# A change to a kernel

A Trainium2 kernel in Tile. Each change is traced through the code before it is run; then its result is given, and at the end why.

## The inputs

From the reference program:

~~~python
D_MODEL = 1024
BATCH = 1
SEQ = 256
DEPTH = 2
N_EVEN = (DEPTH + 1) // 2
N_ODD = DEPTH // 2
D_FF = 2816
RMS_EPS = 1e-6
MIX_WIDTH = D_MODEL
GMLP_WIDTH = MIX_WIDTH // 2
GMLP_GROUPS = 4
GMLP_GROUP_DIM = GMLP_WIDTH // GMLP_GROUPS
GMLP_CHUNK = 128
MOBA_WIDTH = MIX_WIDTH - GMLP_WIDTH
MOBA_HEAD_DIM = 128
MOBA_HEADS = MOBA_WIDTH // MOBA_HEAD_DIM
MOBA_BLOCK = 256
MOBA_TOPK = 3
MOBA_Q_CHUNK = 64
ROPE_THETA = 500000.0
ROT_DIM = MOBA_HEAD_DIM // 4
HYB_IN_WIDTH = 2 * GMLP_WIDTH + 3 * MOBA_WIDTH
CONV_WIDTH = 3
CONV_DIM = D_MODEL
NEG_INF = -1e30
kernel_name = 'hybrid_gmlp_moba_shortconv_macaron'
_drawn_inputs = setup_inputs
def setup_inputs(seed: int = 0) -> dict:
    key = jax.random.key(seed)
    ks = jax.random.split(key, 16)
    def nrm(k, shape, fan_in):
        return jax.random.normal(k, shape, jnp.float32) * (fan_in ** -0.5)
    def gain(k, shape):
        return 1.0 + 0.02 * jax.random.normal(k, shape, jnp.float32)
    return {
        'x': jax.random.normal(ks[0], (BATCH, SEQ, D_MODEL), jnp.float32),
        'positions': jnp.broadcast_to(jnp.arange(SEQ, dtype=jnp.int32)[None, :], (BATCH, SEQ)),
        'ffn_norm': gain(ks[1], (DEPTH, 2, D_MODEL)),
        'ffn_w_gate': nrm(ks[2], (DEPTH, 2, D_MODEL, D_FF), D_MODEL),
        'ffn_w_up': nrm(ks[3], (DEPTH, 2, D_MODEL, D_FF), D_MODEL),
        'ffn_w_down': nrm(ks[4], (DEPTH, 2, D_FF, D_MODEL), D_FF),
        'mix_norm': gain(ks[5], (DEPTH, D_MODEL)),
        'hyb_w_in': nrm(ks[6], (N_EVEN, D_MODEL, HYB_IN_WIDTH), D_MODEL),
        'gmlp_v_norm': gain(ks[7], (N_EVEN, GMLP_WIDTH)),
        'gmlp_w_s': nrm(ks[8], (N_EVEN, GMLP_GROUPS, GMLP_CHUNK, GMLP_CHUNK), GMLP_CHUNK),
        'gmlp_b_s': 1.0 + 0.1 * jax.random.normal(ks[9], (N_EVEN, GMLP_GROUPS, GMLP_CHUNK), jnp.float32),
        'hyb_w_out': nrm(ks[10], (N_EVEN, MIX_WIDTH, D_MODEL), MIX_WIDTH),
        'conv_w_in': nrm(ks[11], (N_ODD, D_MODEL, 3 * CONV_DIM), D_MODEL),
        'conv_w': nrm(ks[12], (N_ODD, CONV_WIDTH, CONV_DIM), CONV_WIDTH),
        'conv_w_out': nrm(ks[13], (N_ODD, CONV_DIM, D_MODEL), CONV_DIM),
        'final_norm': gain(ks[14], (D_MODEL,)),
    }
def setup_inputs(seed=0):
    import zlib
    import numpy as np
    out = dict(_drawn_inputs(seed))
    spreads = {}
    factors = {'ffn_norm': 2.903, 'gmlp_v_norm': 24.603, 'final_norm': 8.257, 'gmlp_b_s': 3.157}
    for name, (base, spread) in spreads.items():
        noise = np.random.default_rng([zlib.crc32(name.encode()), seed]).standard_normal(out[name].shape)
        drawn = base * np.exp(spread * noise) if base else spread * noise
        out[name] = jnp.asarray(drawn.astype(out[name].dtype))
    for name, factor in factors.items():
        out[name] = (out[name] * factor).astype(out[name].dtype)
    return out
~~~

## The kernel

This version passes the check below. Parts that the changes do not touch are left out, as marked.

~~~python
import math
from contextlib import ExitStack
import numpy as np
import concourse.bass as bass
import concourse.tile as tile
from concourse import mybir
from concourse._compat import with_exitstack
F32 = mybir.dt.float32
FR = mybir.dt.float32r
I32 = mybir.dt.int32
AF = mybir.ActivationFunctionType
ALU = mybir.AluOpType
AX = mybir.AxisListType
PSUM = bass.MemoryType.PSUM
P = 128
S = 256
NT = S // P
D = 1024
KB = D // P
FF = 2816
FB = FF // P
EPS = 1e-6
H = 4
# ... lines 24 to 74 stand in the diff
    def next(self, later=False):
        i = self.used
        self.used += 1
        if not later:
            self.catch_up()
        parts = self.parts.pop(i)
        return parts["whi"], parts["wlo"]
@with_exitstack
def block_kernel(ctx: ExitStack, tc: tile.TileContext, a, out):
    nc = tc.nc
    const = ctx.enter_context(tc.tile_pool(name="const", bufs=1))
    wpool = ctx.enter_context(tc.tile_pool(name="w", bufs=1))
# ... lines 87 to 136 stand in the diff
                            pattern=[[-1, P]], channel_multiplier=1)
    ones = const.tile([P, P], F32, name="ones")
    nc.vector.memset(ones, 1.0)
    causal = const.tile([P, NT * P], F32, name="causal")
# ... lines 141 to 143 left out
    warm = const.tile([P, 1], F32, name="warm")
    gains = {}
    def gain_rows(dma, sources):
        rows = act.tile([P, P], F32, tag="rows", bufs=2, name="rows")
        nc.vector.memset(rows, 0.0)
        r0 = 0
        for _, v in sources:
            dma.dma_start(rows[r0:r0 + v.shape[0]], v)
            r0 += v.shape[0]
        def columns():
            m = misc()
            nc.tensor.transpose(m[:, :P], rows, ident)
            g = const.tile([P, r0], F32, name=f"gains_{sources[0][0]}")
            nc.vector.tensor_copy(g, m[:, :r0])
            c = 0
            for name, v in sources:
                gains[name] = g[:, c:c + v.shape[0]]
                c += v.shape[0]
        return columns
    def gain(name, i):
        return gains[name][:, i:i + 1]
    def mm_t(dst, w, x, start, stop):
# ... lines 166 to 171 stand in the diff
        nc.tensor.matmul(dst[:, :S], whi, x[:, S:], start=False, stop=False, skip_group_check=True)
        nc.tensor.matmul(dst[:, :S], wlo, x[:, :S], start=False, stop=stop, skip_group_check=True)
    def mm_n(dst, x, w, start, stop):
        (whi, wlo), (xhi, xlo) = w, x
        nc.tensor.matmul(dst, xhi, whi, start=start, stop=False, skip_group_check=True)
        nc.tensor.matmul(dst, xhi, wlo, start=False, stop=False, skip_group_check=True)
        nc.tensor.matmul(dst, xlo, whi, start=False, stop=stop, skip_group_check=True)
    def rsqrt(dst, src, scale, bias=EPS):
        n = src.shape[-1]
        def tmp(name, dtype=F32):
            return act.tile([P, n], dtype, tag=f"rs_{name}{n}", bufs=1, name=f"rs_{name}")
        v, h, q, z = tmp("v"), tmp("h", I32), tmp("q"), tmp("z")
        nc.vector.tensor_scalar(v, src, scale, bias, op0=ALU.mult, op1=ALU.add)
        nc.vector.tensor_scalar(h, v.bitcast(I32), 1, None, op0=ALU.logical_shift_right)
        nc.vector.tensor_scalar(h, h, -1.0, float(0x5F1FFFF9), op0=ALU.mult, op1=ALU.add)
        y = h.bitcast(F32)
        k = 0.375
        nc.vector.scalar_tensor_tensor(q, y, -0.703952253 * k, y, op0=ALU.mult, op1=ALU.mult)
        nc.vector.tensor_tensor(q, q, v, op=ALU.mult)
        nc.vector.scalar_tensor_tensor(z, q, 0.703952253 * 2.38924456 * k, y, op0=ALU.add, op1=ALU.mult)
        nc.vector.scalar_tensor_tensor(q, z, 1.0 / (k * k), z, op0=ALU.mult, op1=ALU.mult)
        nc.vector.tensor_tensor(q, q, v, op=ALU.mult)
        nc.vector.scalar_tensor_tensor(q, q, -10.0 / 3.0, q, op0=ALU.add, op1=ALU.mult)
        nc.vector.scalar_tensor_tensor(dst, q, 5.0, z, op0=ALU.add, op1=ALU.mult)
    def rsqrt_root(dst, src, scale, bias):
        v, q, y = (act.tile([P, 1], F32, tag=f"rr_{name}", bufs=1, name=f"rr_{name}") for name in "vqy")
        nc.scalar.activation(y, src, AF.Sqrt, scale=scale, bias=bias)
        nc.vector.tensor_scalar(v, src, scale, bias, op0=ALU.mult, op1=ALU.add)
# ... lines 200 to 202 left out
        nc.vector.scalar_tensor_tensor(dst, q, 1.5, y, op0=ALU.add, op1=ALU.mult)
    def half(t, b):
        return t[:, b * S:(b + 1) * S]
    xT = [const.tile([P, 2 * S], F32, name=f"xT{c}") for c in range(KB // 2)]
    class Norm:
        def __init__(self, gain_of):
            self.gain_of = gain_of
            self.x = [None] * KB
            self.acc = act.tile([P, 2 * S], F32, tag="acc", bufs=1, name="acc")
            self.sums = self.rstd = self.rbc = None
        def parts(self, c, src):
# ... lines 214 to 217 left out
            for b in range(2):
                d = 2 * c + b
                hi, lo = half(self.x[d], 0), half(self.x[d], 1)
                nc.vector.scalar_tensor_tensor(lo, half(src, b), self.gain_of(d), hi.bitcast(F32),
                                               op0=ALU.mult, op1=ALU.subtract)
        def squares(self, c):
            if c == 0:
                nc.scalar.activation(self.acc, xT[c], AF.Square)
            else:
                sq = act.tile([P, 2 * S], F32, tag="sq", bufs=2, name="sq")
                nc.scalar.activation(sq, xT[c], AF.Square)
                nc.vector.tensor_tensor(self.acc, self.acc, sq, op=ALU.add)
            if c == KB // 2 - 1:
                self.sums = act.tile([P, S], F32, tag="sums", bufs=1, name="sums")
                nc.vector.tensor_tensor(self.sums, half(self.acc, 0), half(self.acc, 1), op=ALU.add)
        def column(self):
            m = misc()
            for t in range(NT):
                nc.tensor.matmul(m[:, t:t + 1], self.sums[:, t * P:(t + 1) * P], ones[:, :1], start=True, stop=True)
# ... lines 237 to 250 stand in the diff
            norm.parts(c, xT[c])
    def pair(t):
        return t.rearrange("p (b s) -> p b s", b=2)
    def big(name, dtype=F32):
        return act.tile([P, 2, 512], dtype, tag="h", bufs=11, name=name)
    def split(src, j, late=False):
        x = big(f"hx{j}", FR)
        hi, lo = x[:, :, :S], x[:, :, S:]
        nc.scalar.activation(hi, pair(src), AF.Copy)
        def low():
            nc.vector.tensor_tensor(lo, pair(src), hi.bitcast(F32), op=ALU.subtract)
        if late:
            W.afterwards(low)
        else:
            low()
        return [x[:, b] for b in range(2)]
    def copied(p, tag):
        r = act.tile([P, 2 * S], F32, tag=tag, bufs=2, name=tag)
        nc.scalar.activation(pair(r), p, AF.Copy)
        return r
    def added(p, tag):
        r = copied(p[:, :, S:], tag)
        nc.vector.tensor_tensor(pair(r), pair(r), p[:, :, :S], op=ALU.add)
        return r
    def by_token(x, row, tag):
        r = x if len(x.shape) == 2 else act.tile([P, 2 * S], F32, tag=tag, bufs=2, name=tag)
        nc.vector.tensor_tensor(pair(r), pair(x) if len(x.shape) == 2 else x, row.to_broadcast([P, 2, S]),
                                op=ALU.mult)
        return r
    def wcol(w, k, c):
        return w[0][:, k, c * P:(c + 1) * P], w[1][:, k, c * P:(c + 1) * P]
    def t_step(tiles, k, x, start, stop, mm=mm_t):
        for w, p in tiles:
            for b in range(2):
# ... lines 285 to 356 stand in the diff
    small = {}
    def load_small():
        small["turn"] = gain_rows(nc.sync, [
            ("mix", a["mix_norm"].rearrange("l (b p) -> (l b) p", p=P)),
            ("vn", a["gmlp_v_norm"].rearrange("l (b p) -> (l b) p", p=P)),
            ("cw", a["conv_w"].rearrange("l i (b p) -> (l i b) p", p=P))])
        pos = small["pos"] = const.tile([P, NT], I32, name="pos_i")
        nc.sync.dma_start(pos, a["positions"][0].rearrange("(t p) -> p t", p=P))
# ... lines 365 to 373 stand in the diff
                                pattern=[[0, H], [-1, P]], channel_multiplier=1)
    def v3(x):
        return x.rearrange("p (t i) -> p t i", t=NT)
    def angles():
        n = NT * HALF
        def tmp(name):
            return const.tile([P, n], F32, name=name)
        posf = const.tile([P, NT, 1], F32, name="posf")
        nc.vector.tensor_copy(posf[:, :, 0], small["pos"])
        ang, k, kh, kl = tmp("ang"), tmp("ang_k"), tmp("ang_kh"), tmp("ang_kl")
        nc.vector.tensor_tensor(v3(ang), posf.to_broadcast([P, NT, HALF]),
                                small["invf"][:, None, :].to_broadcast([P, NT, HALF]), op=ALU.mult)
# ... lines 386 to 403 left out
    def sines():
        ang, ng = small["ang"]
        sn, cs = (const.tile([P, NT * HALF], F32, name=name) for name in ("sin1", "cos1"))
        nc.scalar.activation(sn, ang, AF.Sin)
        nc.scalar.activation(cs, ng, AF.Sin)
        small["sc"] = sn, cs
    def tables():
        sn, cs = small["sc"]
        cc = const.tile([P, NT, 1, 2, HALF], F32, name="cos2")
        ss = const.tile([P, NT, 1, 2, HALF], F32, name="sin2")
        for j in range(2):
            nc.vector.tensor_copy(cc[:, :, 0, j], v3(cs))
        nc.vector.tensor_scalar(ss[:, :, 0, 0], v3(sn), -1.0, None, op0=ALU.mult)
        nc.vector.tensor_copy(ss[:, :, 0, 1], v3(sn))
        small["rot"] = cc, ss
    def turn_small():
        small["turn"]()
# ... lines 421 to 427 stand in the diff
    xin = act.tile([P, NT, D], F32, tag="xn", bufs=1, name="xin")
    x_src = a["x"][0].rearrange("(t p) d -> p t d", p=P)
    def load_x(c):
        nc.sync.dma_start(xin[:, :, c * S:(c + 1) * S], x_src[:, :, c * S:(c + 1) * S])
    load_x(0)
    for c in range(KB // 2):
        W.load_piece(0, 2 * c, 2 * c + 2)
# ... lines 435 to 441 stand in the diff
    turn()
    norm = Norm(lambda d: gain("ffn", d))
    turned = []
    def turn_x(c, p):
        for b in range(2):
            for t in range(NT):
                nc.tensor.transpose(p[:, b * S + t * P:b * S + (t + 1) * P],
                                    xin[:, t, (2 * c + b) * P:(2 * c + b + 1) * P], ident)
        turned.append(p)
    def prepare(c):
        s, e = 2 * c, 2 * c + 2
        W.high(0, s, e)
        W.low(0, s, e)
        norm.parts(c, turned[c])
        W.high(1, s, e)
        W.low(1, s, e)
    for c in range(2):
        turn_x(c, misc())
# ... lines 460 to 466 stand in the diff
                turn_x(c, p[:, c - 2])
            for c in range(2, KB // 2):
                prepare(c)
    for _ in opened:
# ... lines 471 to 489 stand in the diff
        for c in range(2):
            w = W.next()
            for kk in range(4):
                k = 4 * c + kk
                for t in range(NT):
                    mm_n(p[:, t], tuple(half(norm.x[k], j)[:, t * P:(t + 1) * P] for j in range(2)),
                         (w[0][:, kk], w[1][:, kk]), k == 0, k == KB - 1)
            if c == 0 and mid is not None:
                mid()
        return p
    def scaled(p, name, func=AF.Copy):
        r = big(name)
# ... lines 502 to 504 left out
    def rotary(xs):
        cc, ss = small["rot"]
        for t, x in enumerate(xs):
# ... lines 508 to 510 left out
            tb = act.tile([P, H, 2, HALF], F32, tag="rot_b", bufs=2, name="rot_b")
            nc.vector.tensor_tensor(ta, rot, cc[:, t].to_broadcast([P, H, 2, HALF]), op=ALU.mult)
            for j in range(2):
                nc.vector.tensor_tensor(tb[:, :, j], rot[:, :, 1 - j], ss[:, t, :, j].to_broadcast([P, H, HALF]),
                                        op=ALU.mult)
            nc.vector.tensor_tensor(rot, ta, tb, op=ALU.add)
    def heads_t(xs, name):
        r, p = big(name), ps()
        for t, x in enumerate(xs):
            for h in range(H):
                nc.tensor.transpose(p[:, t, h * P:(h + 1) * P], x[:, h * P:(h + 1) * P], ident)
        for t in range(NT):
            nc.scalar.activation(r[:, t], p[:, t], AF.Copy)
# ... lines 524 to 535 stand in the diff
        state["qt"] = heads_t(state["q"], "qT")
    vg_ps = project(take_k)
    q_t, k_t = state["qt"], heads_t(state["k"], "kT")
    vg = scaled(vg_ps, "vg", AF.Gelu_apprx_tanh)
    ssq = act.tile([P, NT], F32, tag="ssq", name="ssq")
    for t in range(NT):
        junk = act.tile([P, 512], F32, tag="ev_g", bufs=2, name="junk")
# ... lines 543 to 545 left out
    def scores():
        s0p, s1p = misc(), ps()
# ... lines 548 to 556 left out
        for pr, sp, t, n in ((pr0[:, 0], s0p, 0, 4), (pr1[:, 0], s1p[:, 0], 1, 2), (pr1[:, 1], s1p[:, 1], 1, 2)):
# ... lines 558 to 565 left out
            for h in range(n):
                nc.scalar.activation(pr[:, h], pr[:, h], AF.Exp, bias=mx[:, h:h + 1], scale=sc,
                                     accum_out=sm[:, h:h + 1])
            groups.append((t, n, pr, sm))
        r2 = act.tile([P, NT], F32, tag="vrstd", name="vrstd")
        rsqrt(r2, ssq, 1.0 / 512)
        for t in range(NT):
            nc.vector.tensor_scalar(vg[t], vg[t], r2[:, t:t + 1], None, op0=ALU.mult)
    def normalize():
        for t, n, pr, sm in groups:
# ... lines 576 to 589 stand in the diff
    v_sb = scaled(v_ps, "v")
    pt_ab, pt_c = big("pt_ab"), big("pt_c")
    pt_a = [pt_ab[:, c].rearrange("p (h k) -> p h k", h=2) for c in range(2)]
    pt_b = pt_c[:, 0].rearrange("p (h k) -> p h k", h=H)
    p = misc()
    for h in range(H):
        nc.tensor.transpose(p[:, h * P:(h + 1) * P], groups[0][2][:, h], ident)
    for c in range(2):
        nc.vector.tensor_copy(pt_a[c][:, :, :P], p[:, c * S:(c + 1) * S].rearrange("p (h k) -> p h k", h=2))
    p = ps()
# ... lines 600 to 608 left out
    def mix():
# ... lines 610 to 616 left out
                    nc.tensor.matmul(p[:, o:o + P], vg[n][:, g * P:(g + 1) * P], small["wt"][:, g],
                                     start=True, stop=True)
        for c in range(2):
            p, m = m_ps[:, c], ms[:, c]
            for b in range(2):
                g = 2 * c + b
                nc.vector.scalar_tensor_tensor(
                    half(m, b).rearrange("p (n t) -> p n t", n=NT), half(p, b).rearrange("p (n t) -> p n t", n=NT),
                    gain("vn", g), small["b"][:, g:g + 1].to_broadcast([P, NT, P]), op0=ALU.mult, op1=ALU.add)
            mixed.append(m)
    heads = []
    def attend():
        o_ps = [misc(), misc()]
        for c in range(2):
            p = o_ps[c]
            for b in range(2):
                h = 2 * c + b
                hs = slice(h * P, (h + 1) * P)
                nc.tensor.matmul(half(p, b), v_sb[0][:, hs], pt_a[c][:, b], start=True, stop=False)
# ... lines 636 to 642 stand in the diff
    nxt = Norm(lambda d: gain("ffn", KB + d))
    out_projection(cat, nxt, (0, 1, 4, 5, 6, 7, 2, 3))
    norm = nxt
    nxt = Norm(lambda d: gain("ffn", 2 * KB + d))
    ffn(norm, nxt)
    norm = nxt
    nxt = Norm(lambda d: gain("mix", KB + d))
    ffn(norm, nxt)
    norm = nxt
    conv = []
    def convolve(c, cp, xp, r2):
        z = act.tile([P, 2, S + 2], F32, tag="z", bufs=2, name="z")
# ... lines 655 to 660 left out
        for i in (1, 0):
            for b in range(2):
                d = 2 * c + b
                nc.vector.scalar_tensor_tensor(half(y, b), z[:, b, i:i + S], gain("cw", i * KB + d), half(y, b),
                                               op0=ALU.mult, op1=ALU.add)
        nc.vector.tensor_tensor(pair(y), pair(y), norm.rbc2, op=ALU.mult)
        return y
    def conv_pair():
        return t_pair(norm.x, mm=mm_s)[:, :, :S]
    first = []
    for p, tag in zip(open_pairs(norm.x, mm=mm_s), ("ev_g", "ev_u")):
        first.append(copied(p[:, :, :S], tag))
    W.catch_up()
# ... lines 674 to 679 stand in the diff
    for c in range(KB // 2):
        if c == 0:
            cn = copied(conv_pair(), "ev_g")
            W.flush()
            y = convolve(c, cp, xp, r2bc)
        nc.vector.tensor_tensor(pair(y), bp, pair(y), op=ALU.mult)
        conv += split(y, f"v{c}")
        if c < KB // 2 - 1:
            cp, xp = cn if c == 0 else conv_pair(), conv_pair()
            y = convolve(c + 1, cp, xp, r2bc)
            bp = conv_pair()
# ... lines 691 to 698 stand in the diff
    def back():
        for c in range(2):
            p2 = ps()
            for t in range(NT):
                p = p2[:, t]
                for j in range(4):
                    src = xT[2 * c + j // 2][:, (j % 2) * S + t * P:(j % 2) * S + (t + 1) * P]
                    nc.tensor.transpose(p[:, j * P:(j + 1) * P], src, ident)
# ... lines 707 to 713 stand in the diff
            mm_n(y, tuple(half(h[f], j)[:, ts_] for j in range(2)), (w[0][:, f - f0, lo:hi], w[1][:, f - f0, lo:hi]),
                 f == 0, f == FB - 1)
    def finish(y, t, lo, hi, part):
        o = xn[:, t, lo:hi]
        nc.vector.scalar_tensor_tensor(o, y, 0.5, o, op0=ALU.mult, op1=ALU.add)
        junk = act.tile([P, 512], F32, tag="ev_g", bufs=2, name="junk")
        nc.scalar.activation(junk[:, :hi - lo], o, AF.Square, accum_out=part)
    def gained(t, lo, hi):
        nc.vector.tensor_tensor(xn[:, t, lo:hi], xn[:, t, lo:hi], g_bc[:, lo:hi], op=ALU.mult)
    sums = [act.tile([P, 4], F32, tag="ssq_f", bufs=2, name=f"ssq_f{t}") for t in range(NT)]
    base = [act.tile([P, 1], F32, tag="base", bufs=2, name=f"base{t}") for t in range(NT)]
    rf = [act.tile([P, 1], F32, tag="rfin", bufs=2, name=f"rfin{t}") for t in range(NT)]
    blocks = [range(f, min(f + 4, FB)) for f in range(0, FB, 4)]
    p0, p1 = ps(), ps()
    y0 = [p0[:, t] for t in range(NT)]
# ... lines 729 to 734 stand in the diff
        w = W.next()
        if fs[0] == 0:
            for t in range(NT):
                finish(y0[t], t, 0, 512, sums[t][:, 0:1])
                nc.vector.tensor_scalar(base[t], sums[t][:, 0:1], 1.0 / D, EPS, op0=ALU.mult, op1=ALU.add)
                gained(t, 0, 512)
        for t in range(NT):
            for y, lo, hi in y1[t]:
                down(y[:, :hi - lo], w, fs[0], fs, t, lo - 512, hi - 512)
    last = [(fs, W.next()) for fs in blocks[2:]]
    for t in range(NT):
        for j, (y, lo, hi) in enumerate(y1[t]):
            y = y[:, :hi - lo]
            for fs, w in last:
                down(y, w, fs[0], fs, t, lo - 512, hi - 512)
            finish(y, t, lo, hi, sums[t][:, 1 + j:2 + j])
            if hi < D:
                nc.vector.scalar_tensor_tensor(base[t], sums[t][:, 1 + j:2 + j], 1.0 / D, base[t],
                                               op0=ALU.mult, op1=ALU.add)
                gained(t, lo, hi)
            else:
                rsqrt_root(rf[t], sums[t][:, 1 + j:2 + j], 1.0 / D, base[t])
                o = act.tile([P, 512], F32, tag="sq", bufs=2, name="out_a")
                nc.scalar.activation(o, xn[:, t, :512], AF.Copy, scale=rf[t])
                nc.sync.dma_start(out[0, t * P:(t + 1) * P, :512], o)
                o = act.tile([P, 512], F32, tag="ev_u", bufs=2, name="out_b")
# ... lines 761 to 783 left out
~~~

## The check

Each version is built for the chip and then run in the instruction-level simulator with its race detector on. The run must end, and the outputs must be finite and agree with the reference within bounds. A version can fail by a data race, a semaphore race, a deadlock, NaN or inf, wrong values, a read of memory that it has not written, or a refusal by the build. The simulator fills memory that was never written with NaN and refuses most reads of bytes that still belong to an earlier tile. Tile gives a tile its slot at its first write; tiles of one tag take their slots in the order in which the code first writes them, while other ready work may be reordered; a deadlock over slots is found when the kernel is built.

## Change 1, to the kernel above

~~~diff
--- before.py
+++ after.py
@@ -24,51 +24,69 @@
 HD = 128
 HALF = 16
 NEG = -1e30
-RAW_BUFS = 3
-W_BUFS = 4
-AHEAD = W_BUFS - 1
+RAW_BUFS = 5
+HI_BUFS = 4
+LO_BUFS = 3
+AHEAD = 3
+ORDER = "nnsnsnsnssnsnssnsnssnsnssn"
+class Item:
+    def __init__(self, loads, split, sums=(), drop=None):
+        self.loads, self.sums, self.split = loads, sums, split
+        self.drop = [split] if drop is None else drop
 class Weights:
-    def __init__(self, nc, pool, sources):
-        self.nc, self.pool, self.src = nc, pool, sources
+    def __init__(self, nc, pool, items):
+        self.nc, self.pool, self.items = nc, pool, items
+        self.src = [load for item in items for load in item.loads]
+        self.shapes = {name: tuple(src.shape) for name, src in self.src if src is not None}
         self.loaded = self.highs = self.lows = self.used = 0
         self.raw, self.parts, self.queue = {}, {}, []
+        self.free = [f"raw{i}" for i in range(RAW_BUFS)]
     def load_piece(self, i, s, e):
-        src = self.src[i]
-        _, a, b = src.shape
-        if i not in self.raw:
-            self.raw[i] = self.pool.tile([P, a, b], F32, tag="raw", bufs=RAW_BUFS, name=f"raw{i}")
+        name, src = self.src[i]
+        if name not in self.raw:
+            tag = self.free.pop(0)
+            shape = list(src.shape) if src is not None else [P, 4, 512]
+            self.raw[name] = self.pool.tile(shape, F32, tag=tag, bufs=1, name="raw"), tag
             self.loaded = i + 1
-        self.nc.sync.dma_start(self.raw[i][:, s:e], src[:, s:e])
+        if src is not None:
+            self.nc.sync.dma_start(self.raw[name][0][:, s:e], src[:, s:e])
     def load(self):
-        while self.loaded < min(len(self.src), self.lows + RAW_BUFS):
-            i = self.loaded
-            self.load_piece(i, 0, self.src[i].shape[1])
+        while self.loaded < len(self.src) and self.free:
+            src = self.src[self.loaded][1]
+            self.load_piece(self.loaded, 0, 0 if src is None else src.shape[1])
+    def tile(self, i):
+        return self.raw[self.items[i].split][0]
     def part(self, i, tag):
-        _, a, b = self.src[i].shape
         parts = self.parts.setdefault(i, {})
         if tag not in parts:
-            parts[tag] = self.pool.tile([P, a, b], FR, tag=tag, bufs=W_BUFS, name=f"{tag}{i}")
+            parts[tag] = self.pool.tile(list(self.tile(i).shape), FR, tag=tag,
+                                        bufs=HI_BUFS if tag == "whi" else LO_BUFS, name=f"{tag}{i}")
         return parts[tag]
+    def sum(self, i):
+        for dst, x, y, op in self.items[i].sums:
+            self.nc.vector.tensor_tensor(self.raw[dst][0], self.raw[x][0], self.raw[y][0], op=op)
     def high(self, i, s, e):
-        self.nc.scalar.activation(self.part(i, "whi")[:, s:e], self.raw[i][:, s:e], AF.Copy)
+        self.nc.scalar.activation(self.part(i, "whi")[:, s:e], self.tile(i)[:, s:e], AF.Copy)
         self.highs = i + 1
     def low(self, i, s, e):
-        hi, lo = self.part(i, "whi"), self.part(i, "wlo")
-        self.nc.vector.tensor_tensor(lo[:, s:e], self.raw[i][:, s:e], hi[:, s:e].bitcast(F32), op=ALU.subtract)
+        hi, lo, raw = self.part(i, "whi"), self.part(i, "wlo"), self.tile(i)
+        self.nc.vector.tensor_tensor(lo[:, s:e], raw[:, s:e], hi[:, s:e].bitcast(F32), op=ALU.subtract)
         self.lows = i + 1
-        if e == self.src[i].shape[1]:
-            del self.raw[i]
+        if e == raw.shape[1]:
+            for name in self.items[i].drop:
+                self.free.append(self.raw.pop(name)[1])
             self.load()
     def afterwards(self, fn):
         self.queue.append(fn)
     def catch_up(self):
-        n = min(len(self.src), self.used + AHEAD)
+        n = min(len(self.items), self.used + AHEAD)
         while self.highs < n:
-            self.high(self.highs, 0, self.src[self.highs].shape[1])
-        self.flush(min(len(self.src), self.used + AHEAD - 1))
+            self.sum(self.highs)
+            self.high(self.highs, 0, self.tile(self.highs).shape[1])
+        self.flush(min(len(self.items), self.used + AHEAD - 1))
     def flush(self, n=None):
         while self.lows < (self.highs if n is None else n):
-            self.low(self.lows, 0, self.src[self.lows].shape[1])
+            self.low(self.lows, 0, self.tile(self.lows).shape[1])
         queue, self.queue = self.queue, []
         for fn in queue:
             fn()
@@ -87,50 +105,78 @@
     act = ctx.enter_context(tc.tile_pool(name="act", bufs=1))
     psum = ctx.enter_context(tc.tile_pool(name="psum", bufs=1, space=PSUM))
     ctx.enter_context(tc.manual_schedule())
-    def ps():
-        return psum.tile([P, 2, 512], F32, tag="ps", bufs=3, name="ps")
-    def misc():
-        return psum.tile([P, 512], F32, tag="misc", bufs=2, name="misc")
+    turns = {"ps": 0, "m": 0}
+    def ps(i=None):
+        if i is None:
+            i = turns["ps"] = (turns["ps"] + 1) % 3
+        return psum.tile([P, 2, 512], F32, tag=f"ps{i}", bufs=1, name="ps")
+    def misc(i=None):
+        if i is None:
+            i = turns["m"] = (turns["m"] + 1) % 2
+        return psum.tile([P, 512], F32, tag=f"m{i}", bufs=1, name="misc")
     def cols(w):
         return w.rearrange("(kb p) c -> p kb c", p=P)
-    def ffn_sources(l, s, natural):
+    names = iter(range(1 << 20))
+    def chunk(src):
+        name = next(names)
+        return Item([(name, src)], name)
+    def plain_unit(g, u, c):
+        for w in (g, u):
+            for k in range(0, KB, 4):
+                yield chunk(w[:, k:k + 4, c])
+    def sum_unit(g, u, c):
+        b11, b12, b21, b22, t = (next(names) for _ in range(5))
+        lo, hi = slice(0, 4), slice(4, 8)
+        yield Item([(b11, g[:, lo, c])], b11, drop=[])
+        yield Item([(b12, u[:, lo, c]), (t, None)], t, [(t, b11, b12, ALU.subtract)])
+        yield Item([(b22, u[:, hi, c])], b11, [(b12, b12, b22, ALU.add), (b11, b11, b12, ALU.subtract)], drop=[])
+        yield Item([], b22)
+        yield Item([], b12)
+        yield Item([(b21, g[:, hi, c])], b21, drop=[])
+        yield Item([], b11, [(b11, b11, b21, ALU.add)], drop=[b11, b21])
+    def unit_cols(j):
+        return slice(256 + j * 512, 256 + (j + 1) * 512)
+    def ffn_items(l, s, natural):
         g, u, d = (cols(a[n][l, s]) for n in ("ffn_w_gate", "ffn_w_up", "ffn_w_down"))
-        for p in range(FB // 2):
-            yield g[:, :, p * 256:(p + 1) * 256]
-            yield u[:, :, p * 256:(p + 1) * 256]
+        yield chunk(g[:, :, :256])
+        yield chunk(u[:, :, :256])
+        plain = (i for j in (0, 2, 4) for i in plain_unit(g, u, unit_cols(j)))
+        sums = (i for j in (1, 3) for i in sum_unit(g, u, unit_cols(j)))
+        for c in ORDER:
+            yield next(plain if c == "n" else sums)
         if natural:
             for c in range(2):
                 for f in range(0, FB, 4):
-                    yield d[:, f:min(f + 4, FB), c * 512:(c + 1) * 512]
+                    yield chunk(d[:, f:min(f + 4, FB), c * 512:(c + 1) * 512])
         else:
             for dp in range(KB // 2):
                 for f in range(0, FB, 8):
-                    yield d[:, f:min(f + 8, FB), dp * 256:(dp + 1) * 256]
-    def all_sources():
-        yield from ffn_sources(0, 0, False)
+                    yield chunk(d[:, f:min(f + 8, FB), dp * 256:(dp + 1) * 256])
+    def all_items():
+        yield from ffn_items(0, 0, False)
         w = cols(a["hyb_w_in"][0])
         u = 0
         for c in (2, 3, 1, None, 4, None):
             if c is None:
-                yield w[:, :, u * 256:(u + 1) * 256]
+                yield chunk(w[:, :, u * 256:(u + 1) * 256])
                 u += 1
             else:
                 for k in range(0, KB, 4):
-                    yield w[:, k:k + 4, c * 512:(c + 1) * 512]
+                    yield chunk(w[:, k:k + 4, c * 512:(c + 1) * 512])
         w = cols(a["hyb_w_out"][0])
         for c in range(4):
-            yield w[:, :, c * 256:(c + 1) * 256]
-        yield from ffn_sources(0, 1, False)
-        yield from ffn_sources(1, 0, False)
+            yield chunk(w[:, :, c * 256:(c + 1) * 256])
+        yield from ffn_items(0, 1, False)
+        yield from ffn_items(1, 0, False)
         w = cols(a["conv_w_in"][0])
         for c in range(4):
             for part in (1, 2, 0):
-                yield w[:, :, part * 1024 + c * 256:part * 1024 + (c + 1) * 256]
+                yield chunk(w[:, :, part * 1024 + c * 256:part * 1024 + (c + 1) * 256])
         w = cols(a["conv_w_out"][0])
         for c in range(4):
-            yield w[:, :, c * 256:(c + 1) * 256]
-        yield from ffn_sources(1, 1, True)
-    W = Weights(nc, wpool, list(all_sources()))
+            yield chunk(w[:, :, c * 256:(c + 1) * 256])
+        yield from ffn_items(1, 1, True)
+    W = Weights(nc, wpool, list(all_items()))
     ident = const.tile([P, P], F32, name="ident")
     nc.gpsimd.memset(ident, 0.0)
     nc.gpsimd.affine_select(out=ident, in_=ident, compare_op=ALU.not_equal, fill=1.0, base=0,
@@ -166,6 +212,14 @@
         whi, wlo = w
         nc.tensor.matmul(dst, whi, x, start=start, stop=False, skip_group_check=True)
         nc.tensor.matmul(dst[:, :S], wlo, x[:, :S], start=False, stop=stop, skip_group_check=True)
+    def mm_run(dst, ws, xs, start, stop):
+        n = len(xs)
+        for k in range(0, n, 2):
+            for i in (k, k + 1):
+                nc.tensor.matmul(dst, ws[i][0], xs[i], start=start and i == 0, stop=False, skip_group_check=True)
+            for i in (k, k + 1):
+                nc.tensor.matmul(dst[:, :S], ws[i][1], xs[i][:, :S], start=False, stop=stop and i == n - 1,
+                                 skip_group_check=True)
     def mm_s(dst, w, x, start, stop):
         whi, wlo = w
         nc.tensor.matmul(dst[:, :S], whi, x[:, :S], start=start, stop=False, skip_group_check=True)
@@ -237,14 +291,17 @@
             self.rstd = act.tile([P, NT], F32, tag="rstd", bufs=1, name="rstd")
             rsqrt(self.rstd, m[:, :NT], 1.0 / D)
         def broadcast(self):
+            diag = act.tile([P, NT, P], F32, tag="diag", bufs=1, name="diag")
+            for t in range(NT):
+                nc.vector.tensor_scalar(diag[:, t], ident, self.rstd[:, t:t + 1], None, op0=ALU.mult)
             m = misc()
-            nc.tensor.matmul(m[:, :S], ones, self.sums, start=True, stop=True)
+            nc.tensor.matmul(m[:, :S], ones, diag.rearrange("p t i -> p (t i)"), start=True, stop=True)
             self.rbc = act.tile([P, 1, S], F32, tag="rbc", bufs=1, name="rbc")
-            rsqrt(self.rbc[:, 0], m[:, :S], 1.0 / D)
+            nc.scalar.activation(self.rbc[:, 0], m[:, :S], AF.Copy)
             self.rbc2 = self.rbc.to_broadcast([P, 2, S])
-    def residual(norm, y, scale, halves=2):
+    def residual(norm, y, scale):
         for c in y:
-            for b in range(halves):
+            for b in range(2):
                 nc.vector.scalar_tensor_tensor(pair(xT[c]), y[c][:, :, b * S:(b + 1) * S], scale, pair(xT[c]),
                                                op0=ALU.mult, op1=ALU.add)
         for c in y:
@@ -285,72 +342,161 @@
                 mm(p[:, b], wcol(w, k, b), x, start, stop)
     def open_pairs(xs, order=range(KB), mm=mm_t):
         tiles = [(W.next(later=i > 0), ps()) for i in range(2)]
-        W.flush()
+        W.flush(W.used + 1)
         order = list(order)
         for k in order:
             t_step(tiles, k, xs[k], k == order[0], k == order[-1], mm)
         return [p for _, p in tiles]
-    def t_pair(xs, mid=None, mm=mm_t):
+    def t_pair(xs, mid=None, mm=None):
         w, p = W.next(), ps()
         for b in range(2):
             if b and mid is not None:
                 mid()
+            if mm is None:
+                mm_run(p[:, b], [wcol(w, k, b) for k in range(len(xs))], xs, True, True)
+                continue
             for k in range(len(xs)):
                 mm(p[:, b], wcol(w, k, b), xs[k], k == 0, k == len(xs) - 1)
         return p
     def out_projection(h, norm, order):
-        ys = open_pairs(h, order, mm_s)
+        ys = open_pairs(h, order)
         W.catch_up()
-        residual(norm, dict(enumerate(ys)), 1.0, 1)
+        residual(norm, dict(enumerate(ys)), 1.0)
         done = range(2)
         for c in range(2, KB // 2):
-            y = t_pair(h, mm=mm_s)
+            y = t_pair(h)
             for d in done:
                 norm.squares(d)
-            residual(norm, {c: y}, 1.0, 1)
+            residual(norm, {c: y}, 1.0)
             done = [c]
         norm.squares(c)
+    def sums_of(norm):
+        xg = [big(f"xg{k}") for k in range(2)]
+        for d in range(KB):
+            nc.scalar.activation(xg[d // 4].rearrange("p a (b s) -> p (a b) s", b=2)[:, d % 4],
+                                 half(xT[d // 2], d % 2), AF.Copy, scale=norm.gain_of(d))
+        def x(t, k):
+            return xg[k].rearrange("p a (b s) -> p (a b) s", b=2)[:, :, t * P:(t + 1) * P]
+        tmp = [big(f"xs{i}") for i in range(2)]
+        f = [tmp[i // 2][:, i % 2].rearrange("p (b i) -> p b i", b=4) for i in range(4)]
+        nc.vector.tensor_tensor(f[0], x(1, 1), x(1, 0), op=ALU.subtract)
+        nc.vector.scalar_tensor_tensor(f[1], f[0], -1.0, x(0, 0), op0=ALU.mult, op1=ALU.subtract)
+        nc.vector.tensor_tensor(f[2], x(0, 1), f[1], op=ALU.add)
+        nc.vector.tensor_tensor(f[3], x(1, 0), x(0, 0), op=ALU.subtract)
+        parts = []
+        for i in range(4):
+            r = big(f"xp{i}", FR)
+            src = tmp[i // 2][:, i % 2]
+            nc.scalar.activation(r[:, 0], src, AF.Copy)
+            nc.vector.tensor_tensor(r[:, 1], src, r[:, 0].bitcast(F32), op=ALU.subtract)
+            parts.append([[r[:, j, k * P:(k + 1) * P] for j in range(2)] for k in range(4)])
+        return parts
+    room = {}
     def ffn(norm, nxt, hooks=None, opened=None):
-        h = []
+        h = [None] * FB
+        later = []
         def gated(g, u):
             s, v = (by_token(x, norm.rbc, tag) for x, tag in ((g, "ev_g"), (u, "ev_u")))
             nc.scalar.activation(s, s, AF.Silu)
             nc.vector.tensor_tensor(v, s, v, op=ALU.mult)
-            h.extend(split(v, len(h), True))
-        def block_pair(p, tag):
-            if not opened or p > 3:
-                return added(t_pair(norm.x), tag)
-            y = t_pair(norm.x, mm=mm_s)[:, :, :S]
-            return copied(y, tag) if p == 1 else y
-        if opened:
-            g0, u0 = (copied(p[:, :, :S], tag) for p, tag in zip(opened, ("ev_g", "ev_u")))
-        else:
-            g0, u0 = (added(p, tag) for p, tag in zip(open_pairs(norm.x), ("ev_g", "ev_u")))
+            h[:2] = split(v, 0, True)
+        def turned(v, f):
+            def turn(q):
+                m = misc(1)
+                for b in range(2):
+                    for t in range(NT):
+                        o = (2 * q + b) * P
+                        nc.tensor.transpose(m[:, b * S + t * P:b * S + (t + 1) * P], v[t][:, o:o + P], ident)
+                h[f + 2 * q:f + 2 * q + 2] = split(m, f + 2 * q)
+            later.extend([lambda: None, lambda: turn(0), lambda: turn(1)])
+        def x_at(t, d):
+            return tuple(half(norm.x[d], j)[:, t * P:(t + 1) * P] for j in range(2))
+        def times(u, t, dst, src):
+            nc.vector.scalar_tensor_tensor(dst, u, norm.rstd[:, t:t + 1], src, op0=ALU.mult, op1=ALU.mult)
+        def silu(dst, g, t):
+            nc.scalar.activation(dst, g, AF.Silu, scale=norm.rstd[:, t:t + 1])
+        def plain(f):
+            s = []
+            for j in range(2):
+                p = ps(1 + j)
+                for i in range(2):
+                    w = W.next()
+                    for kk in range(4):
+                        for t in range(NT):
+                            mm_n(p[:, t], x_at(t, 4 * i + kk), (w[0][:, kk], w[1][:, kk]), i + kk == 0, i + kk == 4)
+                    if i and j == 0:
+                        for t in range(NT):
+                            s.append(act.tile([P, 512], F32, tag="ev_g", bufs=2, name="s"))
+                            silu(s[t], p[:, t], t)
+                    if i and j == 1:
+                        v = [act.tile([P, 512], F32, tag="ev_u", bufs=2, name="v") for t in range(NT)]
+                        for t in range(NT):
+                            times(p[:, t], t, v[t], s[t])
+                        turned(v, f)
+                    yield
+        def summed(f, xs):
+            p, b = ps(0), misc(0)
+            a, c = p[:, 0], p[:, 1]
+            if "sums" not in room:
+                room["sums"] = act.tile([P, 4, 512], F32, tag="xn", bufs=1, name="r")
+            p1, q15, q16, s0 = (room["sums"][:, i] for i in range(4))
+            def product(dst, x, first, last):
+                w = W.next()
+                for kk in range(4):
+                    mm_n(dst, x(kk), (w[0][:, kk], w[1][:, kk]), first and kk == 0, last and kk == 3)
+            def add(dst, x, y):
+                nc.vector.tensor_tensor(dst, x, y, op=ALU.add)
+            product(a, lambda k: x_at(0, k), True, True)
+            nc.scalar.activation(p1, a, AF.Copy)
+            yield
+            product(c, lambda k: xs[0][k], True, True)
+            add(q15, p1, c)
+            yield
+            product(b, lambda k: xs[1][k], True, True)
+            add(q16, p1, b)
+            yield
+            product(c, lambda k: xs[2][k], False, True)
+            add(q16, q16, c)
+            yield
+            product(b, lambda k: xs[3][k], False, True)
+            add(q15, q15, b)
+            yield
+            product(a, lambda k: x_at(0, 4 + k), False, True)
+            silu(s0, a, 0)
+            times(q16, 0, q16, s0)
+            yield
+            product(b, lambda k: x_at(1, 4 + k), False, True)
+            add(p1, p1, b)
+            silu(p1, p1, 1)
+            times(q15, 1, q15, p1)
+            turned([q16, q15], f)
+            yield
+        ps_pairs = opened or open_pairs(norm.x)
+        xs = sums_of(norm)
+        g0, u0 = (added(p, tag) for p, tag in zip(ps_pairs, ("ev_g", "ev_u")))
         W.catch_up()
-        for p in range(1, FB // 2):
-            g = block_pair(p, "ev_g")
-            if p == 1:
-                if opened:
-                    W.flush()
-                norm.broadcast()
-                if not opened:
-                    gated(g0, u0)
-            u = block_pair(p, "ev_u")
-            if p == 1 and opened:
-                W.flush()
-                gated(g0, u0)
-            gated(g, u)
-            if hooks and p in hooks:
-                hooks[p]()
+        norm.column()
+        norm.broadcast()
+        gated(g0, u0)
+        steps = {"n": (i for j in (0, 2, 4) for i in plain(2 + 4 * j)),
+                 "s": (i for j in (1, 3) for i in summed(2 + 4 * j, xs))}
+        for i, kind in enumerate(ORDER):
+            next(steps[kind])
+            if later:
+                later.pop(0)()
+            if hooks and i in hooks:
+                hooks[i]()
         if nxt is None:
-            return h
+            return h, later
         for c in range(KB // 2):
             y = ps()
             for f0 in range(0, FB, 8):
                 w = W.next()
                 for b in range(2):
-                    for f in range(f0, min(f0 + 8, FB)):
-                        mm_t(y[:, b], wcol(w, f - f0, b), h[f], f == 0, f == FB - 1)
+                    if later:
+                        later.pop(0)()
+                    n = min(8, FB - f0)
+                    mm_run(y[:, b], [wcol(w, i, b) for i in range(n)], h[f0:f0 + n], f0 == 0, f0 + n == FB)
             residual(nxt, {c: y}, 0.5)
             nxt.squares(c)
         return None
@@ -365,9 +511,9 @@
         invf = small["invf"] = const.tile([P, HALF], F32, name="invf")
         nc.sync.dma_start(invf, bass.AP(tensor=a["inv_freq"].tensor, offset=a["inv_freq"].offset,
                                         ap=[[0, P], [1, HALF]]))
-        w_s = small["w"] = const.tile([P, H, P], F32, name="w_s")
+        w_s = small["w"] = act.tile([P, H, P], F32, tag="sq", bufs=2, name="w_s")
         nc.sync.dma_start(w_s, a["gmlp_w_s"][0].rearrange("g t s -> t g s"))
-        b_bc = small["b"] = const.tile([P, H, P], F32, name="b_bc")
+        b_bc = small["b"] = act.tile([P, H, P], F32, tag="z", bufs=2, name="b_bc")
         nc.sync.dma_start(b_bc, bass.AP(tensor=a["gmlp_b_s"].tensor, offset=a["gmlp_b_s"].offset,
                                         ap=[[0, P], [P, H], [1, P]]))
         nc.gpsimd.affine_select(out=w_s, in_=w_s, compare_op=ALU.is_ge, fill=0.0, base=0,
@@ -421,7 +567,7 @@
         wp = misc()
         for g in range(H):
             nc.tensor.transpose(wp[:, g * P:(g + 1) * P], small["w"][:, g], ident)
-        w_t = small["wt"] = const.tile([P, H, P], F32, name="w_t")
+        w_t = small["wt"] = act.tile([P, H, P], F32, tag="z", bufs=2, name="w_t")
         nc.scalar.activation(w_t.rearrange("p g t -> p (g t)"), wp, AF.Copy)
     turn = gain_rows(nc.scalar, [("ffn", a["ffn_norm"].rearrange("l s (b p) -> (l s b) p", p=P))])
     nc.scalar.activation(warm, ones[:, :1], AF.Silu)
@@ -435,7 +581,7 @@
         for j in ((1,), (2, 3), (), ())[c]:
             load_x(j)
         W.load_piece(1, 2 * c, 2 * c + 2)
-    W.load_piece(2, 0, KB)
+    W.load_piece(2, 0, 4)
     m = misc()
     for _ in range(6):
         nc.tensor.matmul(m[:, :P], ones, ones, start=True, stop=True)
@@ -460,7 +606,7 @@
         prepare(c)
     opened = [(tuple(W.part(i, tag) for tag in ("whi", "wlo")), ps()) for i in range(2)]
     for k in range(KB):
-        t_step(opened, k, norm.x[k], k == 0, k == KB - 1, mm_s)
+        t_step(opened, k, norm.x[k], k == 0, k == KB - 1)
         if k == 1:
             p = ps()
             for c in range(2, KB // 2):
@@ -471,19 +617,18 @@
         W.next(later=True)
     for c in (2, 3):
         nc.vector.tensor_copy(xT[c], turned[c])
-    W.high(2, 0, KB)
-    W.low(2, 0, KB)
+    W.high(2, 0, 4)
+    W.low(2, 0, 4)
     for c in (0, 1):
         nc.scalar.activation(xT[c], turned[c], AF.Copy)
     for c in range(KB // 2):
         norm.squares(c)
-    W.high(3, 0, KB)
-    W.low(3, 0, KB)
+    W.high(3, 0, 4)
     def start_hybrid():
         sines()
         turn_small()
     nxt = Norm(lambda d: gain("mix", d))
-    ffn(norm, nxt, {5: load_small, 7: angles, 8: start_hybrid, 9: tables}, [p for _, p in opened])
+    ffn(norm, nxt, {8: load_small, 15: angles, 20: start_hybrid, 21: tables}, [p for _, p in opened])
     norm = nxt
     def project(mid=None):
         p = ps()
@@ -524,12 +669,12 @@
         return [r[:, t] for t in range(NT)]
     q_ps = project()
     norm.column()
+    norm.broadcast()
     state = {}
     def take_q():
         state["q"] = scaled(q_ps, "q")
         rotary(state["q"])
     k_ps = project(take_q)
-    norm.broadcast()
     def take_k():
         state["k"] = scaled(k_ps, "k")
         rotary(state["k"])
@@ -576,14 +721,13 @@
             nc.vector.reciprocal(sm[:, :n], sm[:, :n])
             nc.vector.tensor_tensor(pr, pr, sm[:, :n, None].to_broadcast([P, n, (t + 1) * P]), op=ALU.mult)
     def gate(p):
-        u = act.tile([P, 2 * S], F32, tag="ev_u", bufs=2, name="u")
-        nc.vector.tensor_tensor(pair(u), p[:, :, :S], norm.rbc2, op=ALU.mult)
+        u = by_token(added(p, "ev_u"), norm.rbc, "ev_u")
         nc.scalar.activation(u, u, AF.Gelu_apprx_tanh)
         return u
     def gated(c, u):
         nc.vector.tensor_tensor(mixed[c], mixed[c], u, op=ALU.mult)
         return split(mixed[c], f"c{c}")
-    u_ps = t_pair(norm.x, scores, mm=mm_s)
+    u_ps = t_pair(norm.x, scores)
     u0 = gate(u_ps)
     normalize()
     v_ps = project()
@@ -636,7 +780,7 @@
                 nc.tensor.matmul(p[:, b * S + P:(b + 1) * S], v_sb[1][:, hs], pt_b[:, h], start=False, stop=True)
         for c in range(2):
             heads.extend(split(o_ps[c], f"c{c + 2}"))
-    u_ps = t_pair(norm.x, mix, mm=mm_s)
+    u_ps = t_pair(norm.x, mix)
     cat = gated(0, u0)
     attend()
     cat += gated(1, gate(u_ps)) + heads
@@ -674,6 +818,7 @@
     cp, xp = first[0], pair(first[1])
     bp = pair(copied(conv_pair(), "ev_u"))
     W.flush()
+    norm.column()
     norm.broadcast()
     r2bc = act.tile([P, S], F32, tag=f"rs_v{S}", bufs=1, name="r2bc")[:, None, :]
     nc.vector.tensor_tensor(r2bc, norm.rbc, norm.rbc, op=ALU.mult)
@@ -691,8 +836,7 @@
     nxt = Norm(lambda d: gain("ffn", 3 * KB + d))
     out_projection(conv, nxt, range(KB))
     norm = nxt
-    xn = act.tile([P, NT, D], F32, tag="xn", bufs=1, name="xn")
-    g_bc = const.tile([P, D], F32, name="g_bc")
+    g_bc = act.tile([P, D], F32, tag="gb", bufs=1, name="g_bc")
     def load_final():
         nc.sync.dma_start(g_bc, bass.AP(tensor=a["final_norm"].tensor, offset=a["final_norm"].offset,
                                         ap=[[0, P], [1, D]]))
@@ -707,7 +851,9 @@
             for t in range(NT):
                 p = p2[:, t]
                 nc.vector.tensor_copy(xn[:, t, c * 512:(c + 1) * 512], p)
-    h = ffn(norm, None, {3: load_final, 5: back})
+    h, later = ffn(norm, None, {8: load_final})
+    xn = act.tile([P, NT, D], F32, tag="xn", bufs=1, name="xn")
+    back()
     def down(y, w, f0, fs, t, lo, hi):
         ts_ = slice(t * P, (t + 1) * P)
         for f in fs:
@@ -729,6 +875,8 @@
     for fs in blocks:
         w = W.next()
         for t in range(NT):
+            if later:
+                later.pop(0)()
             down(y0[t], w, fs[0], fs, t, 0, 512)
     y1 = [[(p1[:, 0], 512, 1024)], [(misc(), 512, 768), (misc(), 768, 1024)]]
     for fs in blocks[:2]:
~~~

### Trace

1. The diff, in order.
- Constants: `RAW_BUFS` 3→5, `W_BUFS=4` split into `HI_BUFS = 4` and `LO_BUFS = 3`, `AHEAD = 3`, new `ORDER`.
- `Item`/`Weights`: raw tiles in tags raw0..raw4 with bufs=1, a Python free list, and in-place sums.
- PSUM: tags ps0..2 (two banks each) and m0, m1.
- Item generators: `plain_unit`, `sum_unit`, chunks.
- `mm_run`: paired hi/lo matmuls.
- `broadcast`: now through `diag`; `residual` takes both halves.
- `open_pairs`, `t_pair`, `out_projection`: flush count and mm changes.
- `sums_of` and new `ffn`: tag "h" (11 bufs), tag "xn" for `room["sums"]`, misc(0), misc(1), ps(0..2).
- `w_s`, `b_bc`, `w_t` move to tags sq and z.
- Startup: the piece for item 2 is four blocks, and `high(3)`/`low(3)` go.
- Hooks {8, 15, 20, 21}; earlier `column`/`broadcast`; `xn` moves after the last ffn; pops of `later` in the tail.

2. Algebra of `sum_unit` and `summed`. Weights in order: B11; B11-B12; B11-B12-B22; B22; B12+B22; B21; B11-B12-B22+B21. Left operands: A11; f0=A22-A21; f1=A21-A22-A11; f2=A12+f1; f3=A21-A11; A12; A22. For q16 = P1+f1·(B11-B12-B22)+f0·(B11-B12)+f2·B22, the A11 coefficient is B11-(B11-B12-B22)-B22=B12, that of A12 is B22, and A21 and A22 cancel. This is u for token block 0. q15 gives A21·B12+A22·B22. Bank a ends as A11·B11+A12·B21, and p1+b as A21·B11+A22·B21. All four are right.

3. Does continuing a bank after a read of it keep the sum? `product(c, ..., False, True)` issues no start, so bits set by the earlier start stay set. The Trainium skill's PSUM page says a matmul without `first_mm` adds where the bit is set, and allows a synchronised mid-group read. Each of a, b, c is a 512-fp32 bank of its own. Closed.

4. `ORDER` by index: s at 2,4,6,8,9,11,13 and 14,16,18,19,21,23,24; n at the other 12. That is 14 s steps (2×7) and 12 n steps (3×4), matching the generators.

5. Tag "h", 11 slots. `sums_of` writes 8 tiles (xg 2, xs 2, xp 4), `h[:2]` is the ninth, and the turns of plain unit 0 at indices 6 and 7 are the tenth and eleventh. At 14, 15, 17, 18 tiles 12 to 15 take the slots of xg and xs, read already. Tile 16 (index 25) takes xp0, last read at 16; tiles 17 to 19 take xp1 to xp3, last read at 18, 19, 21. Fits exactly.

6. Raw slots. At `high(i)`, items up to i-2 are lowered. For the item with b12 and t (item 6), four drops plus five slots give nine loads, and t is the eighth. For b22 (item 8), six drops give eleven loads, and b22 is the tenth. For b22 of the second unit, sixteen drops give 21, and it is the twentieth. No missing name arises.

7. `broadcast`: ones.T @ diag gives rstd[j,t] in column (t j) on every partition. `self.rstd` is written by `column()`, which the diff calls first in `ffn`, in the hybrid and before the convolution. Closed.

8. PSUM tag m0 during hooks. `b = misc(0)` of the second sum unit is first written at index 18 and is used again at 21 and 24. Hook 20 runs `start_hybrid`, hence `turn_small`, with `m = misc()` in `columns` and then `wp = misc()`. Two consecutive turns give indices 0 and 1 in some order, so one is tag m0 with bufs=1, written between accesses of b. Under strict program order the PE transpose would wait for a slot that only later PE matmuls can release. Whether other ready work can pass it under `manual_schedule` is not printed, so this is a strong suspicion rather than a certain stop.

9. wlo slots in ordinary use. `next()` at item i leaves highs through i+3 (4 tiles) and lows through i+2 (3 tiles). `high(i+3)` reuses item i-1's slot, whose matmuls were written earlier. `open_pairs` flushes to `W.used + 1` = i+3, again three lows. Does any place hold more than three items? The tail does.

10. The tail: `blocks = [range(f, min(f + 4, FB)) for f in range(0, FB, 4)]` gives 6 blocks (0,4,8,12,16,20). `last = [(fs, W.next()) for fs in blocks[2:]]` therefore takes four items, j..j+3, with no `down` between the calls. First call: lows through j+2, three wlo tiles. Second call: used = j+2, and `flush(min(len(self.items), self.used + AHEAD - 1))` reaches j+4, so `low(j+3)` is written. Its `wlo` is a fourth live tile under `bufs=HI_BUFS if tag == "whi" else LO_BUFS`, that is three slots. The four whi tiles fit.

11. Can an earlier slot be free then? Items j, j+1, j+2 are read only by the later loop `for fs, w in last: down(y, w, ...)`, nested inside `for t in range(NT)` and the pieces of `y1[t]`. `down` calls `mm_n`, which multiplies by `wlo` every time. wlo[j] is read last under t=1, columns 768 to 1024. The t=0 group needs wlo[j+3] in its fourth `down`, before its `finish`. So the first write of wlo[j+3] waits for release of wlo[j], which waits for the t=1 reads.

12. Could reordering escape this? The y tile of t=1 differs from that of t=0 (p1[:, 0] against two misc tiles), so bypassing on PE would be needed to run the t=1 reads of j ahead of the t=0 chain. Written order puts the t=0 use of wlo[j+3] ahead of the t=1 matmuls on the same PE queue, which executes MATMULs in order. Also `return parts["whi"], parts["wlo"]` of the fourth call was traced after the blocked first write. In the old version wlo had `W_BUFS = 4`, so four held tiles fitted; the new constant of three removes that.

13. Remaining: `xn` is made after all `summed` steps, but the turns left in `later` still read `room["sums"]` in the same tag "xn", bufs=1. At the end of the last ffn four entries remain: t1 of the second sum unit, which transposes q16/q15, an empty one, and two turns of plain2. `back()` writes `xn` before `later.pop(0)()` runs t1 in the tail. So the new xn waits for release of the old tile, whose reader is written afterwards: a second slot cycle in written order, met earlier in the kernel.

14. Forecast: three slot waits point backwards in written order (m0 at hook 20, xn before the last turn, wlo in the tail). The firmest is wlo: four tiles must be live with three slots. The arithmetic and raw bookkeeping close. The expected first failure is a slot deadlock reported at build.

Verdict before the run: it deadlocks (chance of passing: 5 in 100).

### Result

The version deadlocked.

~~~text
DeadlockException: Deadlock detected!
Tile misc_983 (needed by I-984, InstMatmult from kernel.py::569) is waiting for a slot of tag 'm0' of pool 'psum' (bufs=1); all of that tag's slots are held by misc_746.
Tile raw_1019 (needed by I-1020, InstDMACopy from kernel.py::52) is waiting for a slot of tag 'raw1' of pool 'w' (bufs=1); all of that tag's slots are held by raw_554.
If the tiles on a line above must be live at the same time, raise bufs= for their tag or give some of them another tag.
  line 928, in kernel: with tile.TileContext(nc) as tc:
~~~

## Trying a fix

Step 8 found it: line 569 is the `wp` transpose, whose `misc_983` needs `m0` while `misc_746`, the second sum unit's `b = misc(0)`, awaits steps 21 and 24. The `raw1` wait likely follows. Steps 10 and 13 find the slot cycles in `wlo` and `xn`, mended too.

~~~diff
--- before.py
+++ after.py
@@ -198,5 +198,5 @@
             r0 += v.shape[0]
         def columns():
-            m = misc()
+            m = misc(1)
             nc.tensor.transpose(m[:, :P], rows, ident)
             g = const.tile([P, r0], F32, name=f"gains_{sources[0][0]}")
@@ -565,5 +565,5 @@
     def turn_small():
         small["turn"]()
-        wp = misc()
+        wp = misc(1)
         for g in range(H):
             nc.tensor.transpose(wp[:, g * P:(g + 1) * P], small["w"][:, g], ident)
@@ -853,4 +853,5 @@
                 nc.vector.tensor_copy(xn[:, t, c * 512:(c + 1) * 512], p)
     h, later = ffn(norm, None, {8: load_final})
+    later.pop(0)()
     xn = act.tile([P, NT, D], F32, tag="xn", bufs=1, name="xn")
     back()
@@ -880,5 +881,5 @@
             down(y0[t], w, fs[0], fs, t, 0, 512)
     y1 = [[(p1[:, 0], 512, 1024)], [(misc(), 512, 768), (misc(), 768, 1024)]]
-    for fs in blocks[:2]:
+    for fs in blocks[:3]:
         w = W.next()
         if fs[0] == 0:
@@ -890,5 +891,5 @@
             for y, lo, hi in y1[t]:
                 down(y[:, :hi - lo], w, fs[0], fs, t, lo - 512, hi - 512)
-    last = [(fs, W.next()) for fs in blocks[2:]]
+    last = [(fs, W.next()) for fs in blocks[3:]]
     for t in range(NT):
         for j, (y, lo, hi) in enumerate(y1[t]):
~~~

Both hook transposes use `m1`, whose tiles are read out at once. One early pop finishes the reads of `room["sums"]` before `xn`; three pops remain and still precede blocks 16 and 20. The last list holds three items, matching `LO_BUFS`. No buffer grows. The remaining risk is a numerical error or race that the deadlock hid, since the block sums and the left-out lines have not run. Chance of passing: 77 in 100.

The patched version passed the check.

The passing run confirms that moving both hook transposes to `misc(1)` ends the reported wait. The `wlo` and `xn` hunks were never tested alone, and the patched version was not run on a chip. "slot cycles in `wlo` and `xn`" is half false: only `wlo` is one, so the early pop was not needed. The patch cures the fault; it gives up m0 for these transposes and puts the t=0 `finish` of columns 512 to 1024 behind the t=1 matmuls of block 8.

## Why change 1 failed

The rule is that a slot of a `bufs=1` tag is released only after its tile's last access. It comes from the message and the stated slot rule. The build did not move the later matmuls of the holder ahead of the blocked transposes on TensorE's queue. Before the change, one `misc` tag had two slots for any tile, and no generator kept a tile across a hook.

On a chip. The build stops while the instructions are being ordered, so no program exists and nothing reaches a chip.

The trace in hindsight. Step 8 decided it: it found m0 and hook 20, but left them "a strong suspicion rather than a certain stop". Two steps are false.

Step 1: "`high(3)`/`low(3)` go". Only `low(3)` goes; the diff keeps the other call as `W.high(3, 0, 4)`. The forecast does not rest on it.

Step 13: "a second slot cycle in written order, met earlier in the kernel". The new `xn` is written by VectorE copies, while the last readers of `room["sums"]` are TensorE transposes that need only m1, so they can go on. The patched version moves those transposes ahead of `back()`, so its run does not test this wait; the argument rests on the code.

Step 14 counts three slot waits that point backwards in written order, and all three do. Only m0 and wlo are cycles, though, and m0, in the first `ffn`, is the one reported, not the wlo wait that the step calls the firmest. The wlo cycle of steps 10 to 12 recounts correctly: four held items, three slots. It was not run alone; the patched version holds three.

Step 5 also rests on the unseen tag of `norm.x`.

To carry over. When PSUM tiles get their own bufs=1 tags and a generator keeps one across steps, list each hook that runs between its first and last access and check which tag its tiles take. For a suspected slot cycle, take each access that the release waits for, and the work that this access depends on, and check whether any of it stands, on its own engine's queue, behind the blocked write or behind work that needs that write.
